# A change to a kernel

A Trainium2 kernel in raw Bass. Each change is traced through the code before it is run; then its result is given, and at the end why.

## The inputs

From the reference program:

~~~python
D_MODEL = 1024
BATCH = 1
SEQ = 512
DEPTH = 2
N_HEADS = D_MODEL // 128
HEAD_DIM = 64
ATTN_W = N_HEADS * 2 * HEAD_DIM
CONV_CH = D_MODEL
CONV_K = 31
D_FF = ((8 * D_MODEL // 3 + 255) // 256) * 256
NUM_BUCKETS = 32
MAX_DISTANCE = 128
Q_BLOCK = 128
N_BRANCH = 2
MIX_IN = 3 * ATTN_W + 2 * CONV_CH + N_BRANCH * D_MODEL
N_MOD = 9
EPS = 1e-6
kernel_name = "hybrid_diffattn_conformer_conv_macaron_adaln"
_drawn_inputs = setup_inputs
def setup_inputs(seed: int = 0) -> dict:
    key = jax.random.key(seed)
    ks = jax.random.split(key, 32)
    def nrm(k, shape, scale):
        return jax.random.normal(k, shape, jnp.float32) * scale
    def gain(k, shape):
        return 1.0 + 0.05 * jax.random.normal(k, shape, jnp.float32)
    L, D = DEPTH, D_MODEL
    return {
        "x": nrm(ks[0], (BATCH, SEQ, D), 1.0),
        "c": nrm(ks[1], (BATCH, D), 1.0),
        "ffn1_norm": gain(ks[2], (L, D)),
        "ffn1_w_in": nrm(ks[3], (L, D, 2 * D_FF), D ** -0.5),
        "ffn1_w_out": nrm(ks[4], (L, D_FF, D), D_FF ** -0.5),
        "mix_norm": gain(ks[5], (L, D)),
        "w_mix_in": nrm(ks[6], (L, D, MIX_IN), D ** -0.5),
        "lambda_q1": nrm(ks[7], (L, HEAD_DIM), 0.1),
        "lambda_k1": nrm(ks[8], (L, HEAD_DIM), 0.1),
        "lambda_q2": nrm(ks[9], (L, HEAD_DIM), 0.1),
        "lambda_k2": nrm(ks[10], (L, HEAD_DIM), 0.1),
        "subln_gain": gain(ks[11], (L, 2 * HEAD_DIM)),
        "w_attn_branch": nrm(ks[12], (L, ATTN_W, D), ATTN_W ** -0.5),
        "conv_dw": nrm(ks[13], (L, CONV_K, CONV_CH), CONV_K ** -0.5),
        "conv_dw_bias": nrm(ks[14], (L, CONV_CH), 0.02),
        "conv_ln_gain": gain(ks[15], (L, CONV_CH)),
        "conv_ln_bias": nrm(ks[16], (L, CONV_CH), 0.02),
        "w_conv_branch": nrm(ks[17], (L, CONV_CH, D), CONV_CH ** -0.5),
        "w_mix_out": nrm(ks[18], (L, D, D), D ** -0.5),
        "ffn2_norm": gain(ks[19], (L, D)),
        "ffn2_w_in": nrm(ks[20], (L, D, 2 * D_FF), D ** -0.5),
        "ffn2_w_out": nrm(ks[21], (L, D_FF, D), D_FF ** -0.5),
        "ada_w": nrm(ks[22], (L, D, N_MOD * D), 0.5 * D ** -0.5),
        "ada_b": nrm(ks[23], (L, N_MOD * D), 0.02),
        "rel_bias": nrm(ks[24], (N_HEADS, NUM_BUCKETS), 0.5),
        "final_norm": gain(ks[25], (D,)),
    }
def setup_inputs(seed=0):
    import zlib
    import numpy as np
    out = dict(_drawn_inputs(seed))
    spreads = {}
    factors = {'ffn1_norm': 5.051,
     'mix_norm': 4.316,
     'lambda_q1': 5.259,
     'lambda_k1': 59.56,
     'lambda_q2': 8.0,
     'lambda_k2': 8.0,
     'subln_gain': 6.356,
     'conv_dw_bias': 8.0,
     'conv_ln_gain': 6.245,
     'conv_ln_bias': 28.801,
     'ffn2_norm': 5.474}
    for name, (base, spread) in spreads.items():
        noise = np.random.default_rng([zlib.crc32(name.encode()), seed]).standard_normal(out[name].shape)
        drawn = base * np.exp(spread * noise) if base else spread * noise
        out[name] = __import__('jax').numpy.asarray(drawn.astype(out[name].dtype))
    for name, factor in factors.items():
        out[name] = (out[name] * factor).astype(out[name].dtype)
    return out
~~~

## The kernel

This version passes the check below. Parts that the changes do not touch are left out, as marked.

~~~python
import math
from contextlib import ExitStack
import numpy as np
import concourse.bass as bass
from concourse import mybir
from concourse.bass import ds
F32 = mybir.dt.float32
F32R = mybir.dt.float32r
ACT = mybir.ActivationFunctionType
ALU = mybir.AluOpType
P = 128
D = 1024
TOK = 512
DEPTH = 2
HEADS = D // 128
HD = 64
CK = 31
# ... lines 18 to 23 left out
KT = D // P
FT = FF // P
QB = TOK // P
# ... lines 27 to 34 left out
ROWS_MAX = 4
# ... lines 36 to 38 left out
PH_USES = dict(ffn1_in=FT, ffn1_out=KT // 2, mix=3 * HEADS, gb=KT // 2, ab=KT // 2, brb=KT // 2, mo=KT // 2, ffn2_in=FT, ffn2_out=KT // 2)
def starts(sizes):
    out, at = {}, 0
# ... lines 42 to 46 left out
USE0, USES = starts(PH_USES)
AUXN = 3 + HEADS + 2
AUX_NORM = (0, 1, AUXN - 1)
# ... lines 50 to 53 left out
UNITS = 3 * KT + HEADS + KT
UNIT_NORM = (0, KT, UNITS - KT)
UNIT_HEAD, UNIT_LN = 2 * KT, 2 * KT + HEADS
ZERO_FFN1, ZERO_CONV, ZERO_LN, ZERO_MO, ZERO_FFN2, ZEROS = 1, 2, 3, 4, 5, 5
LN_MEAN, LN_VAR = 2, 4
SPLIT_AFTER = (1, 3)
LN_UNITS = {4: (0, 1), 5: (2, 3), 6: (4, 5, 6), 7: (7,)}
PC_NORM = (0, 8, 16)
# ... lines 62 to 67 stand in the diff
    n = np.maximum(dist, 0)
    exact = BUCKETS // 2
    nf = np.maximum(n, 1).astype(np.float32)
# ... lines 71 to 79 left out
def build(nc, a, onehot, out):
    ctx = ExitStack()
    names = {}
    def sem(name):
        if name not in names:
            names[name] = ctx.enter_context(nc.semaphore(name))
        return names[name]
    place = [(nc.sbuf_base + 31) // 32 * 32]
    def at(name, shape, dt, offset=None):
        size = int(np.prod(shape[1:])) * 4
        if offset is None:
            offset = place[0]
            place[0] += (size + 31) // 32 * 32
        assert offset + size <= nc.sbuf_usable_end - 64, name
        return nc.alloc_sbuf_tensor_at(name, shape, dt, offset=offset)
    KB = 1024
    X = at("x_res", [P, KT, TOK], F32)
    h0 = place[0]
    HHI = at("h_hi", [P, KT, TOK], F32R)
    HLO = at("h_lo", [P, KT, TOK], F32R)
    r0 = place[0]
    place[0] += 96 * KB
    raw = [at(f"w_raw{s}", [P, 8, P], F32) for s in range(2)]
    whi = [at(f"w_hi{s}", [P, 8, P], F32R) for s in range(2)]
    wlo = [at(f"w_lo{s}", [P, 8, P], F32R) for s in range(2)]
# ... lines 105 to 111 stand in the diff
               for i in range(4)]
    acc0 = place[0]
    ACC = at("ada_acc", [P, D], F32)
    mr0 = place[0]
    MR = at("mod_rows", [P, TOK], F32)
    ACCH = at("ada_acc_hi", [P, D], F32R, raw_at)
    ACCL = at("ada_acc_lo", [P, D], F32R, raw_at + 4 * KB)
    SELR = at("row_select_r", [P, 64 + ROWS_MAX - 1], F32R)
    SEL = at("row_select", [P, 64 + ROWS_MAX - 1], F32)
    BT = at("bias_tile", [P, TOK], F32)
    ident = at("ident", [P, P], F32)
    invd = at("inv_d", [P, P], F32)
    PT = at("params", [P, DEPTH * PC], F32)
    PT2 = at("params2", [P, 2 * KT], F32)
    CA = at("c_act", [P, KT], F32)
# ... lines 127 to 132 stand in the diff
    spare = at("spare", [P, 1], F32)
    eps = at("eps", [P, 1], F32)
    root_warm = at("root_warm", [P, 1], F32)
# ... lines 136 to 145 left out
    AOHI = at("ao_hi", [P, KT, TOK], F32R, r0)
    AOLO = at("ao_lo", [P, KT, TOK], F32R, r0 + 16 * KB)
# ... lines 148 to 153 left out
    QT = at("q_t", [P, TOK], F32, ph)
    KTT = at("k_t", [P, TOK], F32, ph + 2 * KB)
    VT = at("v_t", [P, TOK], F32, ph + 4 * KB)
    OT = at("o_t", [P, TOK], F32, mr0)
    V = at("v", [P, QB, P], F32, ph + 6 * KB)
    WT = at("weights_t", [P, QB, TOK], F32, ph + 8 * KB)
    GB = at("gate_b", [P, KT, TOK], F32, ph)
    CLO = at("conv_lo", [P, KT, TOK], F32R, ph + 16 * KB)
    PR = [[at(f"probs{par}_{m}", [P, (3 + par) * P], F32, ph + 16 * KB + par * 3 * KB + m * (3 + par) * 512)
# ... lines 163 to 165 left out
    CAB = [at(f"conv_part{i}", [P, TOK], F32, z0 + 2176 + 2 * KB * i) for i in range(2)]
    ADA0 = at("ada_first", [P, KT, 2 * D], F32, r0)
    XS = at("x_rows", [P, QB, D], F32, r0 + 64 * KB)
    s0 = r0 + 80 * KB
    PV = [at(f"param_rows{l}", [P, P], F32, s0 + 512 * l) for l in range(DEPTH)]
    PV2 = at("param_rows2", [P, P], F32, s0 + 1024)
    OH = at("onehot_sb", [P, TOK + P], F32, s0 + 1536)
    TBR = at("table_rows", [P, BUCKETS], F32, s0 + 4096)
# ... lines 174 to 180 stand in the diff
    bank = [ctx.enter_context(nc.psum_tensor(f"bank{i}", [P, TOK], F32)) for i in range(8)]
    G = bank[0:2]
    S = bank[2:4]
    TP = bank[4:6]
    O = bank[6]
    AUX = bank[7]
    ROW_BANKS = ((O, AUX), (TP[1], TP[0]))
# ... lines 188 to 193 left out
    AOHI2, AOLO2, CW2 = flat(AOHI), flat(AOLO), flat(CW)
# ... lines 195 to 202 left out
    w_ada = a["ada_w"].rearrange("l (k p) f -> p (l k) f", p=P)
# ... lines 204 to 207 left out
    w_used = [sem(f"w_used{s}") for s in range(2)]
    acc_read = [sem(f"acc_read{b}") for b in range(2)]
    @block.sync
    def _(sp):
        def slab(pair, slot, src, n=8):
# ... lines 213 to 226 left out
        for l in range(DEPTH):
            pair = l * PAIRS
# ... lines 229 to 248 left out
        for half in range(2):
            for t in range(QB):
                sp.wait_ge(sem("y_ready"), (half + 1) * KT // 2)
                c0 = half * (D // 2)
                sp.dma_start(out[0, t * P:(t + 1) * P, c0:c0 + D // 2], YO[:, t, c0:c0 + D // 2]).then_inc(sem("y_out"), 16)
        sp.wait_ge(sem("y_out"), 16 * 2 * QB)
# ... lines 255 to 257 left out
    def _(pool):
        pool.memset(ident[:, :], 0.0).then_inc(sem("ident0"), 1)
        pool.memset(invd[:, :], 1.0 / D).then_inc(sem("consts"), 1)
        pool.memset(eps[:, :], EPS).then_inc(sem("consts"), 1)
        pool.memset(SEL[:, :], 0.0).then_inc(sem("sel0"), 1)
        pool.wait_ge(sem("sel0"), 1)
        pool.memset(SEL[:, ROWS_MAX - 1:ROWS_MAX], 1.0).then_inc(sem("consts"), 1)
# ... lines 265 to 272 stand in the diff
                    pool.wait_ge(sem("mod_summed"), seq + 1)
                else:
# ... lines 275 to 281 stand in the diff
            with pool.Fori(0, CHUNKS_IN[0]) as g:
                ada_chunk(l, g + 2, l * NMOD + g)
            with pool.Fori(0, CHUNKS_OUT) as g:
                ada_chunk(l, g + (2 + CHUNKS_IN[0]), l * NMOD + CHUNK_SEQ["ffn1_out"] + g)
            if l + 1 < DEPTH:
                with pool.Fori(0, CHUNKS_IN[1]) as g:
                    pool.wait_ge(acc_read[1], l * USES + USE0["mo"])
# ... lines 289 to 292 left out
    def _(act):
        def w_hi_part(pair, slot, n=8):
            act.wait_ge(w_raw[slot], (pair + 1) * 16)
            act.wait_ge(w_used[slot], pair)
            act.activation(whi[slot][:, 0:n, :], raw[slot][:, 0:n, :], ACT.Copy).then_inc(w_hi[slot], 1)
        def root(aux, unit, scale=1.0):
# ... lines 299 to 302 left out
        def unit_split(u, b, first, hi, func, scale, bias):
            act.wait_ge(sem("unit_t"), u + 1)
            act.wait_ge(sem("unit_lo"), u if first else u - 1)
            act.activation(F[b][:, :], T[b][:, :], func, bias=bias, scale=scale).then_inc(sem("unit_f"), 1)
            act.activation(hi, T[b][:, :], func, bias=bias, scale=scale).then_inc(sem("unit_hi"), 1)
# ... lines 308 to 310 left out
        def norm_units(l, k, pair):
            root(l * AUXN + AUX_NORM[k], l * UNITS + UNIT_NORM[k])
            for j in range(KT):
# ... lines 314 to 317 left out
                if j in SPLIT_AFTER:
                    w_hi_part(pair + 1, SPLIT_AFTER.index(j))
        def plain_hi(n, j):
            act.wait_ge(sem("ac_ready"), n + 1)
            act.activation(tile(HHI2, j), tile(X2, j), ACT.Copy, scale=AC[:, n % 3, ds(j, 1)]).then_inc(sem("plain_hi"), 1)
        def square_x(bank_use, t, n8, j):
            act.wait_ge(acc_read[t], bank_use + 1)
            act.wait_ge(sem("ssum_add"), n8 + j)
# ... lines 326 to 352 stand in the diff
            if h == len(BR):
                act.wait_ge(sem("br_again"), 16)
            act.activation(BR[h % len(BR)][:, 0:TOK], ROW_BANKS[h % 2][0][:, :], ACT.Copy).then_inc(sem("br_part"), 1)
            act.activation(BR[h % len(BR)][:, TOK:TOK + P], ROW_BANKS[h % 2][1][:, 0:P], ACT.Copy).then_inc(sem("br_copied"), 1)
            act.wait_ge(sem("br_copied"), h + 1)
            act.wait_ge(sem("br_part"), h + 1)
# ... lines 359 to 372 stand in the diff
            act.dma_start(BT[:, :], src).then_inc(sem("bt_in"), 16)
        load_bias_tile(0)
        for l in range(DEPTH):
            for w in range(2):
                n_in, n_out = f"ffn{w + 1}_in", f"ffn{w + 1}_out"
                norm_units(l, 2 * w, l * PAIRS + PAIR0[n_in])
                act.wait_ge(sem("first_gate"), l * 2 + w + 1)
                act.activation(T[0][:, :], F[1][:, :], ACT.Tanh, scale=0.5).then_inc(sem("g_tanh"), 1)
                act.wait_ge(sem("first_s"), l * 2 + w + 1)
                act.activation(SHI[:, 0, :], F[0][:, :], ACT.Copy).then_inc(sem("s_hi"), 1)
                with act.Fori(1, FT) as i:
                    p = l * PAIRS + PAIR0[n_in] + i
                    u = l * USES + USE0[n_in] + i
                    w_hi_part(p + 1, 0)
                    act.wait_ge(acc_read[0], u)
                    act.activation(T[0][:, :], G[0][:, :], ACT.Tanh, scale=0.5).then_inc(sem("g_tanh"), 1)
                    w_hi_part(p + 1, 1)
                    act.wait_ge(acc_read[1], u + 1)
                    act.activation(tile(SHI2, i), F[0][:, :], ACT.Copy).then_inc(sem("s_hi"), 1)
# ... lines 392 to 398 stand in the diff
                            plain_hi(l * 3 + 1 + 2 * w, i * 2 + m // 3)
                if w == 1:
                    continue
                norm_units(l, 1, l * PAIRS + PAIR0["mix"])
                def weights(i, hh):
                    act.wait_ge(sem("t_ready"), hh * 4 + (QB - i))
                    act.activation(WT[:, 0:i + 1, i * P:(i + 1) * P],
                                   TP[i % 2][:, 0:(i + 1) * P].rearrange("p (j t) -> p j t", t=P),
                                   ACT.Copy).then_inc(sem("wt_ready"), 1)
                def head_output(hh):
                    act.wait_ge(sem("o_ready"), hh + 1)
                    act.activation(OT[:, :], O[:, :], ACT.Copy).then_inc(sem("o_copied"), 1)
                    act.activation(SQ[:, :], O[:, :], ACT.Square).then_inc(sem("o_read"), 1)
                def mix(h, first):
# ... lines 413 to 415 left out
                    def exps(i):
                        par, si, n = i % 2, hh * 4 + (QB - 1 - i), (i + 1) * P
                        for m in range(2):
                            act.wait_ge(sem("max_done"), si * 2 + (m + 1))
                            act.activation(PR[par][m][:, 0:n], PR[par][m][:, 0:n], ACT.Exp, bias=nmx[:, par, m:m + 1],
                                           scale=-1.0, accum_out=rsum[:, par, m:m + 1]).then_inc(sem("exp_done"), 1)
                    def first_map(i):
                        par, si, n = i % 2, hh * 4 + (QB - 1 - i), (i + 1) * P
                        act.wait_ge(sem("inv_ready"), si + 1)
                        act.activation(PR[par][0][:, 0:n], PR[par][0][:, 0:n], ACT.Copy,
                                       scale=rinv[:, par, 0:1]).then_inc(sem("first_scaled"), 1)
# ... lines 427 to 467 left out
                for j in range(KT):
# ... lines 469 to 479 left out
                    if j < KT // 2:
                        act.activation(GB[:, 2 * j + 1, :], G[1][:, :], ACT.Tanh, scale=0.5).then_inc(acc_read[1], 1)
                    if j == 0:
                        unit_hi(l * UNITS + UNIT_HEAD + HEADS - 1, 0, AOHI[:, HEADS - 1, :])
                    if j == LN_MEAN:
                        act.wait_ge(sem("aux_ready"), l * AUXN + AUX_MEAN + 1)
                        act.activation(F[1][:, :], AUX[:, :], ACT.Copy).then_inc(sem("aux_read"), 1)
                    if j in (LN_MEAN, LN_MEAN + 1):
                        for n in range(4 * (j - LN_MEAN), 4 * (j - LN_MEAN) + 4):
                            act.wait_ge(sem("xc_ready"), l * KT + n + 1)
                            act.wait_ge(sem("lnadd"), l * KT + n)
                            act.activation(SQ[:, :], C[:, n, :], ACT.Square).then_inc(sem("lnsq"), 1)
                    if j == LN_VAR:
                        root(l * AUXN + AUX_VAR, l * UNITS + UNIT_LN)
                    for n in LN_UNITS.get(j, ()):
                        unit_split(l * UNITS + UNIT_LN + n, n % 2, n == 0, CHI[:, n, :], ACT.Silu,
                                   PT[:, ds(l * PC + PC_LNG + n, 1)], PT[:, ds(l * PC + PC_LNB + n, 1)])
                with act.Fori(0, KT // 2) as i:
                    for t in range(2):
                        w_hi_part(l * PAIRS + PAIR0["brb"] + i + 1, t)
                        act.wait_ge(sem("merged"), l * KT + i * 2 + (t + 1))
# ... lines 501 to 507 stand in the diff
        for j in range(KT):
            act.wait_ge(sem("yt_ready"), j + 1)
            act.activation(YO[:, :, j * P:(j + 1) * P], TP[j % 2][:, :].rearrange("p (t c) -> p t c", c=P), ACT.Copy)\
# ... lines 511 to 513 left out
    def _(dve):
        def w_lo_part(pair, slot, n=8):
            dve.wait_ge(w_hi[slot], pair + 1)
            dve.tensor_tensor(wlo[slot][:, 0:n, :], raw[slot][:, 0:n, :], whi[slot][:, 0:n, :].bitcast(F32),
                              ALU.subtract).then_inc(w_lo[slot], 1)
        def clear_sum():
            dve.memset(SSUM[:, :], 0.0).then_inc(sem("ssum_clear"), 1)
# ... lines 521 to 533 left out
        def unit_lo(u, b, lo, hi, shift=None):
# ... lines 535 to 561 left out
        def shift_columns(l, k):
            n = l * 3 + k
            sh = MODC[:, l * (NMOD * KT) + 3 * k * KT:l * (NMOD * KT) + (3 * k + 1) * KT]
            dve.tensor_copy(SHP[:, k, :, 0], sh).then_inc(sem("shift_parts"), 1)
            dve.wait_ge(sem("shift_parts"), 2 * n + 1)
            dve.tensor_tensor(SHP[:, k, :, 1], sh, SHP[:, k, :, 0].bitcast(F32), ALU.subtract).then_inc(sem("shift_parts"), 1)
        def plain_lo(n, j):
            dve.wait_ge(sem("plain_hi"), n * KT + j + 1)
            dve.scalar_tensor_tensor(out=tile(HLO2, j), in0=tile(X2, j), scalar=AC[:, n % 3, ds(j, 1)],
                                     in1=tile(HHI2, j).bitcast(F32), op0=ALU.mult, op1=ALU.subtract).then_inc(sem("plain_lo"), 1)
# ... lines 572 to 575 left out
        def add_square(n8, j):
            dve.wait_ge(sem("sq_ready"), n8 + j + 1)
            dve.wait_ge(sem("ssum_add"), n8 + j)
            dve.tensor_tensor(SSUM[:, :], SSUM[:, :], SQ[:, :], ALU.add).then_inc(sem("ssum_add"), 1)
# ... lines 580 to 595 left out
        def mod_rows(turn):
            dve.wait_ge(sem("mod_summed"), turn + 1)
            dve.wait_ge(sem("mod_turned"), turn)
            dve.tensor_copy(MR[0:64, :], O[0:64, :]).then_inc(sem("mod_copied"), 1)
        def mod_columns(layer, hc, rows, turn):
            dve.wait_ge(sem("mod_turned"), turn + 1)
            dve.tensor_tensor(MODC[:, ds(layer * (NMOD * KT) + hc * 4, rows * 4)], O[:, 0:rows * 4],
                              PT[:, ds(layer * PC + PC_ADA + hc * 4, rows * 4)], ALU.add).then_inc(sem("modc_ready"), 1)
        def scale_columns(l, k):
            return dve.scalar_tensor_tensor(out=AC[:, k, :], in0=MODC[:, ds(l * (NMOD * KT) + (3 * k + 1) * KT, KT)],
                                            scalar=1.0, in1=PT[:, ds(l * PC + PC_NORM[k], KT)], op0=ALU.add, op1=ALU.mult)
        def gate_columns(l, k):
            return dve.tensor_scalar(GC[:, k, :], MODC[:, ds(l * (NMOD * KT) + (3 * k + 2) * KT, KT)],
                                     0.5 if k == 1 else 0.25, None, ALU.mult)
        dve.memset(TB[BUCKETS:BUCKETS + 1, :], FAR).then_inc(sem("tb_rows"), 1)
        clear_sum()
        sum_cleared(1)
        dve.wait_ge(sem("ptp_ready"), 1)
# ... lines 614 to 654 stand in the diff
            dve.scalar_tensor_tensor(out=nlam[:, l:l + 1], in0=lam_exp[:, 2 * l + 1:2 * l + 2], scalar=lam_init,
                                     in1=lam_exp[:, 2 * l:2 * l + 1], op0=ALU.subtract, op1=ALU.subtract)\
                .then_inc(sem("lam_ready"), 1)
            dve.tensor_scalar(subg[:, l:l + 1], PT[:, l * PC + PC_SUB:l * PC + PC_SUB + 1], 1.0 - lam_init, None,
                              ALU.mult).then_inc(sem("lam_ready"), 1)
        dve.wait_ge(sem("lam_ready"), 2 * DEPTH)
        for l in range(DEPTH):
            for w in range(2):
                n_in, n_out = f"ffn{w + 1}_in", f"ffn{w + 1}_out"
# ... lines 664 to 666 left out
                dve.tensor_scalar(F[1][:, :], F[1][:, :], wshift[:, 0:1], None, ALU.add).then_inc(sem("first_gate"), 1)
                dve.wait_ge(sem("first_gate"), f + 1)
                dve.wait_ge(sem("g_tanh"), f * FT + 1)
                dve.scalar_tensor_tensor(out=T[1][:, :], in0=T[0][:, :], scalar=1.0, in1=F[1][:, :],
                                         op0=ALU.add, op1=ALU.mult).then_inc(sem("first_t"), 1)
                dve.wait_ge(sem("first_t"), f + 1)
                dve.scalar_tensor_tensor(out=F[0][:, :], in0=SQ[:, :], scalar=wshift[:, 1:2], in1=T[1][:, :],
                                         op0=ALU.add, op1=ALU.mult).then_inc(sem("first_s"), 1)
# ... lines 675 to 712 left out
                if w and chunks:
                    dve.wait_ge(sem("modc_ready"), (l + 1) * NMOD + 1)
                    scale_columns(l + 1, 0).then_inc(sem("ac_ready"), 1)
                    shift_columns(l + 1, 0)
                    dve.wait_ge(sem("ac_ready"), l * 3 + 4)
                if w == 0:
                    dve.wait_ge(sem("modc_ready"), l * NMOD + CHUNKS_IN[0] + 1)
                    scale_columns(l, 1)
                    gate_columns(l, 0).then_inc(sem("ac_ready"), 1)
                    shift_columns(l, 1)
                    dve.wait_ge(sem("ac_ready"), l * 3 + 2)
                clear_sum()
                with dve.Fori(0, KT // 2) as i:
                    for m in range(6):
                        p = l * PAIRS + PAIR0[n_out] + i * 3 + m // 2
                        if w == 0:
                            seq = l * NMOD + CHUNK_SEQ[n_out] + i
                            if m == 5:
                                mod_rows(seq + 1)
                            for k in OUT_STEPS[m][:1]:
                                ada_step(seq, k)
                        if m % 3 == 2:
# ... lines 735 to 741 stand in the diff
                        if w == 0:
                            for k in OUT_STEPS[m][1:]:
                                ada_step(seq, k)
                            if m == 3:
                                chunk_parts(seq)
                    if w == 0:
                        mod_columns(l, i * 2 + (4 + 2 * CHUNKS_IN[0]), 2, seq + 1)
# ... lines 749 to 751 left out
                dve.wait_ge(sem("modc_ready"), l * NMOD + CHUNKS_IN[0] + CHUNKS_OUT + 1)
# ... lines 753 to 755 left out
                g.then_inc(sem("ac_ready"), 1)
# ... lines 757 to 765 left out
                            dve.wait_ge(sem("cw_ready"), DEPTH)
# ... lines 767 to 906 left out
                with dve.Fori(0, KT // 2) as i:
                    for t in range(2):
                        j = i * 2 + t
                        w_lo_part(l * PAIRS + PAIR0["brb"] + i + 1, t)
                        if t == 0:
                            dve.wait_ge(acc_read[1], l * USES + USE0["brb"] + i)
                        dve.scalar_tensor_tensor(out=T[t][:, :], in0=tile(GB2, j), scalar=1.0, in1=G[t][:, :],
                                                 op0=ALU.add, op1=ALU.mult).then_inc(acc_read[t], 1)
                        dve.wait_ge(acc_read[t], l * USES + USE0["brb"] + i + 1)
                        dve.wait_ge(sem("m_lo"), l * KT + j)
                        dve.tensor_tensor(F[t][:, :], tile(GA2, j), T[t][:, :], ALU.add).then_inc(sem("merged"), 1)
# ... lines 918 to 920 left out
                clear_sum()
                with dve.Fori(0, KT // 2) as i:
                    for t in range(2):
# ... lines 924 to 930 stand in the diff
        for j in range(KT):
            dve.wait_ge(sem("unit_lo"), DEPTH * UNITS)
            if j >= 2:
                dve.wait_ge(sem("yt_ready"), j - 1)
            dve.scalar_tensor_tensor(out=T[j % 2][:, :], in0=X[:, j, :], scalar=PT2[:, j:j + 1], in1=RSTD[:, :],
                                     op0=ALU.mult, op1=ALU.mult).then_inc(sem("unit_t"), 1)
    @block.tensor
    def _(pe):
        def slab(pair, slot, acc, hi, lo, k0=0, n=8, first=True, last=True, ready=None, at=()):
            pe.wait_ge(w_hi[slot], pair + 1)
            pe.wait_ge(w_lo[slot], pair + 1)
            for k in range(n):
                if ready:
                    ready(k0 + k)
                if k in at:
                    at[k]()
                wh, wl = whi[slot][:, k, :], wlo[slot][:, k, :]
                pe.matmul(acc, wh, hi[:, k0 + k, :], start=first and k == 0, stop=False)
# ... lines 949 to 955 stand in the diff
                    at[k]()
                for slot, n in ((1, k - lag), (0, k)):
                    if not 0 <= n < KT:
                        continue
                    if n == 0:
                        pe.wait_ge(w_hi[slot], pair + 1)
                        pe.wait_ge(w_lo[slot], pair + 1)
                    if slot == 0:
                        ready(n)
# ... lines 965 to 985 stand in the diff
        def mean(aux, src):
# ... lines 987 to 996 stand in the diff
            mm.then_inc(sem("mod_summed"), 1)
        def mod_sum_parts(turn):
            pe.wait_ge(sem("acc_parts"), turn)
            pe.wait_ge(sem("modc_ready"), turn)
            for r in range(2):
                one = SELR[:, ROWS_MAX - 1 - r:ROWS_MAX - 1 - r + 64]
                pe.matmul(O[0:64, :], one, ACCH[:, r * TOK:(r + 1) * TOK], start=(r == 0), stop=False)
                mm = pe.matmul(O[0:64, :], one, ACCL[:, r * TOK:(r + 1) * TOK], start=False, stop=(r == 1))
            mm.then_inc(sem("mod_summed"), 1)
        def mod_turn(turn, rows):
            pe.wait_ge(sem("mod_copied"), turn + 1)
            for q in range(4):
                mm = pe.matmul(O[:, q:4 * rows:4], MR[0:64, q * P:(q + 1) * P], ident[0:64, 0:rows], start=True, stop=True)
            mm.then_inc(sem("mod_turned"), 1)
# ... lines 1011 to 1049 stand in the diff
                n_in, n_out = f"ffn{w + 1}_in", f"ffn{w + 1}_out"
                def ffn_tile(i):
                    p = l * PAIRS + PAIR0[n_in] + i
                    u = l * USES + USE0[n_in] + i
                    pe.wait_ge(acc_read[0], u)
                    slab(p, 0, G[0][:, :], HHI, HLO)
# ... lines 1056 to 1085 left out
                def turn_weights(i, hh):
# ... lines 1087 to 1092 left out
                    for j in range(i + 1):
                        mm = pe.transpose(TP[i % 2][:, j * P:(j + 1) * P], PR[i % 2][0][:, j * P:(j + 1) * P], ident[:, :])
                    mm.then_inc(sem("t_ready"), 1)
                def values(hh):
                    pe.wait_ge(sem("wt_ready"), hh * 4 + 4)
                    pe.wait_ge(sem("o_read"), hh)
                    for j in range(QB):
                        mm = pe.matmul(O[:, j * P:TOK], V[:, j, :], WT[:, j, j * P:TOK], start=(j == 0), stop=(j == QB - 1))
# ... lines 1101 to 1104 left out
                def mix(h, first):
# ... lines 1106 to 1108 left out
                    def scores(i):
                        si, n = hh * 4 + (QB - 1 - i), (i + 1) * P
                        pe.wait_ge(sem("max_done"), si * 2)
                        for m in range(2):
                            mm = pe.matmul(S[m][:, 0:n], QT[m * HD:(m + 1) * HD, i * P:(i + 1) * P],
                                           KTT[m * HD:(m + 1) * HD, 0:n], start=True, stop=True)
                        mm.then_inc(sem("s_ready"), 1)
                    def turn_v():
                        pe.wait_ge(acc_read[0], b + 2)
                        pe.wait_ge(sem("wt_ready"), hh * 4)
                        for j in range(QB):
                            mm = pe.transpose(TP[0][:, j * P:(j + 1) * P], VT[:, j * P:(j + 1) * P], ident[:, :])
# ... lines 1121 to 1172 left out
                with pe.Fori(0, KT // 2) as i:
                    for t in range(2):
                        pe.wait_ge(acc_read[t], l * USES + USE0["brb"] + i)
                        slab(l * PAIRS + PAIR0["brb"] + i, t, G[t][:, :], CHI, CLO,
                             ready=lambda k: pe.wait_ge(sem("unit_lo"), l * UNITS + UNIT_LN + k + 1))
                with pe.Fori(0, KT // 2) as i:
                    for t in range(2):
# ... lines 1180 to 1186 stand in the diff
                pe.wait_ge(sem("y_ready"), j - 1)
            for t in range(QB):
                mm = pe.transpose(TP[j % 2][:, t * P:(t + 1) * P], T[j % 2][:, t * P:(t + 1) * P], ident[:, :])
            mm.then_inc(sem("yt_ready"), 1)
    ctx.close()
NAMES = ["x", "c", "ffn1_norm", "ffn1_w_in", "ffn1_w_out", "mix_norm", "w_mix_in", "lambda_q1", "lambda_k1",
         "lambda_q2", "lambda_k2", "subln_gain", "w_attn_branch", "conv_dw", "conv_dw_bias", "conv_ln_gain",
# ... lines 1194 to 1211 left out
~~~

## The check

Each version is built for the chip and then run in the instruction-level simulator with its race detector on. The run must end, and the outputs must be finite and agree with the reference within bounds. A version can fail by a data race, a semaphore race, a deadlock, NaN or inf, wrong values, a read of memory that it has not written, or a refusal by the build. The simulator fills memory that was never written with NaN and refuses most reads of bytes that still belong to an earlier tile.

## Change 1, to the kernel above

~~~diff
--- before.py
+++ after.py
@@ -62,6 +62,7 @@
 PC_DWB, PC_LNG, PC_LNB, PC_SUB, PC_ADA = 24, 32, 40, 48, 49
 PC = PC_ADA + NMOD * KT
 DVE_TAPS = CK
+BIAS_FIRST = 3
 def bias_selection():
     x = np.arange(TOK + P)
     dist = (TOK - 1) - x
@@ -105,7 +106,9 @@
     SQ = at("squares", [P, TOK], F32)
     SSUM = at("running_sum", [P, TOK], F32)
     RSTD = at("rstd", [P, TOK], F32)
+    t0 = place[0]
     T = [at(f"scaled{i}", [P, TOK], F32) for i in range(2)]
+    JUNK = [at(f"row_junk{i}", [P, D], F32, t0 + i * 4 * KB) for i in range(2)]
     F = [at(f"full{i}", [P, TOK], F32) for i in range(2)]
     raw_at = place[0]
     ada_raw = [at(f"ada_raw{i}", [P, D], F32, None if i < 2 else r0 + 2 * FT * TOK * 4 + (i - 2) * 4 * KB)
@@ -127,6 +130,7 @@
     MODC = at("modulation", [P, DEPTH * NMOD * KT], F32)
     AC = at("norm_scale", [P, 3, KT], F32)
     GC = at("gates", [P, 3, KT], F32)
+    row_sq = at("row_squares", [P, QB], F32)
     SHP = at("shift_parts", [P, 3, KT, 2], F32R)
     wshift = at("w_shift", [P, 2], F32)
     CW = at("conv_taps", [P, DEPTH * HEADS, CK], F32)
@@ -174,7 +178,7 @@
     TB = at("table_t", [P, HEADS], F32, s0 + 4224)
     TBX = at("table_wide", [P, HEADS, P], F32, s0 + 4256)
     LV = at("lambda_rows", [P, DEPTH, 4, HD], F32, s0 + 8352)
-    ACC0 = at("ada_acc_first", [P, 2 * D], F32, h0 + 16 * KB)
+    ACC0 = at("ada_acc_first", [P, 2 * D], F32, raw_at)
     BR = [at(f"bias_row{i}", [P, TOK + P], F32, h0 + (8 if i < 3 else 24) * KB + 2560 * (i % 3)) for i in range(6)]
     CWR = at("tap_rows", [P, DEPTH, D], F32, h0)
     YO = at("y_rows", [P, QB, D], F32, r0)
@@ -265,8 +269,14 @@
         pool.wait_ge(sem("ident0"), 1)
         pool.affine_select(out=ident[:, :], in_=ident[:, :], compare_op=ALU.not_equal, fill=1.0, base=0,
                            pattern=[[-1, P]], channel_multiplier=1).then_inc(sem("consts"), 1)
-        for k in range(KT):
-            pool.dma_start(ADA0[:, k, :], w_ada[:, k, 0:2 * D]).then_inc(sem(f"ada0_in{k}"), 16)
+        for part in (1, 0):
+            for k in range(KT):
+                cut = slice(part * D, (part + 1) * D)
+                pool.dma_start(ADA0[:, k, cut], w_ada[:, k, cut]).then_inc(sem(f"ada0_{('shift', 'scale')[part]}{k}"), 16)
+        for l in range(DEPTH):
+            for n, name in enumerate(("lambda_q1", "lambda_k1", "lambda_q2", "lambda_k2")):
+                pool.dma_start(LV[:, l, n, :], bass.AP(a[name].tensor, l * HD, [[0, P], [1, HD]]))\
+                    .then_inc(sem("lambda_in"), 16)
         def ada_chunk(layer, m, seq):
             for k in range(KT):
                 if k < 4:
@@ -275,7 +285,7 @@
                     pool.wait_ge(sem("ada_step"), seq * KT + (k - 3))
                 pool.dma_start(ada_raw[k % 4][:, :], w_ada[:, ds(layer * KT + k, 1), ds(m * D, D)].rearrange("p o f -> p (o f)"))\
                     .then_inc(sem(f"ada_in{k % 4}"), 16)
-        pool.wait_ge(sem("ada0_step"), KT)
+        pool.wait_ge(sem("ada0_step"), 2 * KT)
         pool.wait_ge(sem("lam_dots"), 2 * DEPTH)
         pool.wait_ge(sem("br_ready"), HEADS)
         for l in range(DEPTH):
@@ -326,27 +336,14 @@
             act.activation(SQ[:, :], tile(X2, j), ACT.Square).then_inc(sem("sq_ready"), 1)
         act.dma_start(PV2[KT:2 * KT, :], a["c"][0, :].rearrange("(r c) -> r c", c=P)).then_inc(sem("rows2_in"), 16)
         act.dma_start(PV2[0:KT, :], a["final_norm"].rearrange("(r c) -> r c", c=P)).then_inc(sem("rows2_in"), 16)
-        for l in range(DEPTH):
-            act.dma_start(CWR[0:CK, l, :], a["conv_dw"][l, :, :]).then_inc(sem("taps_in"), 16)
         act.dma_start(TBR[0:HEADS, :], a["rel_bias"]).then_inc(sem("table_in"), 16)
         act.dma_start(OH[0:BUCKETS + 1, :], onehot).then_inc(sem("table_in"), 16)
         for l in range(DEPTH):
-            for n, name in enumerate(("lambda_q1", "lambda_k1", "lambda_q2", "lambda_k2")):
-                act.dma_start(LV[:, l, n, :], bass.AP(a[name].tensor, l * HD, [[0, P], [1, HD]]))\
-                    .then_inc(sem("lambda_in"), 16)
+            act.dma_start(CWR[0:CK, l, :], a["conv_dw"][l, :, :]).then_inc(sem("taps_in"), 16)
         act.wait_ge(sem("pt_ready"), 1)
         act.activation(CA[:, :], PT2[:, KT:2 * KT], ACT.Silu).then_inc(sem("ca_ready"), 1)
         act.wait_ge(sem("consts"), 4)
-        for j in range(KT):
-            act.wait_ge(sem("xp_ready"), j + 1)
-            act.activation(X[:, j, :], bank[2 + j % 2][:, :], ACT.Copy).then_inc(sem("x_ready"), 1)
-            act.wait_ge(sem("ssum_add"), j)
-            act.activation(SQ[:, :], bank[2 + j % 2][:, :], ACT.Square).then_inc(sem("sq_ready"), 1)
-        act.wait_ge(sem("tapsp_ready"), DEPTH)
-        for l in range(DEPTH):
-            act.activation(CW2[:, l * HEADS * CK:(l + 1) * HEADS * CK], G[l][:, 0:HEADS * CK], ACT.Copy)\
-                .then_inc(sem("cw_ready"), 1)
-        for h in range(HEADS):
+        def bias_row(h):
             act.wait_ge(sem("br_ready"), h + 1)
             if h >= len(BR):
                 act.wait_ge(sem(f"br_out{h % len(BR)}"), 16)
@@ -359,14 +356,30 @@
             act.dma_start(BD[h, :].rearrange("(p x) -> p x", p=P), BR[h % len(BR)][:, :]).then_inc(sem(f"br_out{h % len(BR)}"), 16)
             if h == 0:
                 act.dma_start(BD[HEADS, :].rearrange("(p x) -> p x", p=P), BR[0][:, :]).then_inc(sem("br_again"), 16)
+        for h in range(BIAS_FIRST):
+            bias_row(h)
+        for j in range(KT):
+            act.wait_ge(sem("xp_ready"), j + 1)
+            act.activation(X[:, j, :], bank[2 + j % 2][:, :], ACT.Copy).then_inc(sem("x_ready"), 1)
+        for h in range(BIAS_FIRST, HEADS):
+            bias_row(h)
+        for s in range(2):
+            w_hi_part(0, s)
+        for t in range(QB):
+            if t >= 2:
+                act.wait_ge(sem("rows_squared"), t - 1)
+            act.activation(JUNK[t % 2][:, :], XS[:, t, :], ACT.Square, accum_out=row_sq[:, t:t + 1]).then_inc(sem("rows_squared"), 1)
+        act.wait_ge(sem("tapsp_ready"), DEPTH)
+        for l in range(DEPTH):
+            act.activation(CW2[:, l * HEADS * CK:(l + 1) * HEADS * CK], G[l][:, 0:HEADS * CK], ACT.Copy)\
+                .then_inc(sem("cw_ready"), 1)
         for i in range(len(BR)):
             act.wait_ge(sem(f"br_out{i}"), 16 * len(range(i, HEADS, len(BR))))
+        act.wait_ge(sem("cw_ready"), DEPTH)
+        for j in range(KT):
+            plain_hi(0, j)
         act.wait_ge(sem("lam_dots"), 2 * DEPTH)
         act.activation(lam_exp[:, :], lam_dot[:, :], ACT.Exp).then_inc(sem("lam_exps"), 1)
-        for s in range(2):
-            w_hi_part(0, s)
-        for j in range(KT):
-            plain_hi(0, j)
         def load_bias_tile(h):
             src = BD[ds(h, 1), :]
             src = bass.AP(src.tensor, src.offset + (P - 1), [[TOK + P - 1, P], [1, TOK]])
@@ -392,7 +405,7 @@
                 with act.Fori(0, KT // 2) as i:
                     for m in range(6):
                         if m % 3 == 2:
-                            square_x(l * USES + USE0[n_out] + i, m // 3, (l * 3 + 1 + 2 * w) * KT, i * 2 + m // 3)
+                            square_x(l * USES + USE0[n_out] + i, m // 3, (l * 3 + 2 * w) * KT, i * 2 + m // 3)
                         w_hi_part(l * PAIRS + PAIR0[n_out] + i * 3 + m // 2 + 1, m % 2,
                                   OUTG[(m + 2) % 3] if m < 4 else 8)
                         if m % 3 == 2 and l * 3 + 1 + 2 * w < DEPTH * 3:
@@ -501,7 +514,7 @@
                         act.activation(tile(MHI2, i * 2 + t), F[t][:, :], ACT.Copy).then_inc(sem("m_hi"), 1)
                 with act.Fori(0, KT // 2) as i:
                     for t in range(2):
-                        square_x(l * USES + USE0["mo"] + i, t, (l * 3 + 2) * KT, i * 2 + t)
+                        square_x(l * USES + USE0["mo"] + i, t, (l * 3 + 1) * KT, i * 2 + t)
                         w_hi_part(l * PAIRS + PAIR0["mo"] + i + 1, t)
                         plain_hi(l * 3 + 2, i * 2 + t)
         root(DEPTH * AUXN, DEPTH * UNITS)
@@ -614,41 +627,56 @@
         dve.tensor_copy(PT2[:, :], O[:, 0:2 * KT]).then_inc(sem("pt_ready"), 1)
         dve.wait_ge(sem("consts"), 4)
         dve.tensor_copy(SELR[:, :], SEL[:, :]).then_inc(sem("selr"), 1)
-        acc = ACC0[:, :]
-        dve.wait_ge(sem("ca_ready"), 1)
-        for j in range(KT):
-            add_square(0, j)
         dve.wait_ge(sem("tbp_ready"), 1)
         dve.tensor_scalar(TB[0:BUCKETS, :], TP[0][0:BUCKETS, 0:HEADS], -1.0, None, ALU.mult).then_inc(sem("tb_rows"), 1)
         dve.wait_ge(sem("tb_rows"), 2)
         dve.tensor_copy(TBX[0:BUCKETS + 1, :, :], TB[0:BUCKETS + 1, :].unsqueeze(2).to_broadcast([BUCKETS + 1, HEADS, P]))\
             .then_inc(sem("tbx_ready"), 1)
+        def first_step(part, k):
+            acc, cut = ACC0[:, part * D:(part + 1) * D], slice(part * D, (part + 1) * D)
+            n = (1 - part) * KT + k
+            dve.wait_ge(sem(f"ada0_{('shift', 'scale')[part]}{k}"), 16)
+            if k == 0:
+                dve.tensor_scalar(acc, ADA0[:, 0, cut], CA[:, 0:1], None, ALU.mult).then_inc(sem("ada0_step"), 1)
+                return
+            dve.wait_ge(sem("ada0_step"), n)
+            dve.scalar_tensor_tensor(out=acc, in0=ADA0[:, k, cut], scalar=CA[:, k:k + 1], in1=acc,
+                                     op0=ALU.mult, op1=ALU.add).then_inc(sem("ada0_step"), 1)
+        dve.wait_ge(sem("ca_ready"), 1)
         for k in range(KT):
-            dve.wait_ge(sem(f"ada0_in{k}"), 16)
-            if k == 0:
-                dve.tensor_scalar(acc, ADA0[:, 0, :], CA[:, 0:1], None, ALU.mult).then_inc(sem("ada0_step"), 1)
-                continue
-            dve.wait_ge(sem("ada0_step"), k)
-            dve.scalar_tensor_tensor(out=acc, in0=ADA0[:, k, :], scalar=CA[:, k:k + 1], in1=acc,
-                                     op0=ALU.mult, op1=ALU.add).then_inc(sem("ada0_step"), 1)
+            first_step(1, k)
+            if k in (4, 5):
+                l = k - 4
+                dve.wait_ge(sem("ptp_ready"), l + 2)
+                dve.tensor_copy(PT[:, l * PC:(l + 1) * PC], G[l][:, 256:256 + PC]).then_inc(sem("pt_ready"), 1)
+        w_lo_part(0, 0)
+        dve.wait_ge(sem("scale0_summed"), 1)
+        dve.tensor_copy(MR[0:64, :], O[0:64, :]).then_inc(sem("scale0_copied"), 1)
+        w_lo_part(0, 1)
+        dve.wait_ge(sem("scale0_turned"), 1)
+        dve.tensor_tensor(MODC[:, KT:2 * KT], O[:, 0:KT], PT[:, PC_ADA + KT:PC_ADA + 2 * KT], ALU.add).then_inc(sem("scale0_ready"), 1)
+        dve.wait_ge(sem("scale0_ready"), 1)
+        scale_columns(0, 0).then_inc(sem("ac_ready"), 1)
+        dve.wait_ge(sem("ac_ready"), 1)
+        first_step(0, 0)
+        for j in range(KT):
+            plain_lo(0, j)
+            if 0 < j:
+                first_step(0, j)
+            if j == 3:
+                for t in range(QB):
+                    dve.wait_ge(sem("rows_squared"), t + 1)
+                    dve.tensor_scalar(SSUM[:, t * P:(t + 1) * P], ident[:, :], row_sq[:, t:t + 1], None, ALU.mult)\
+                        .then_inc(sem("row_sums"), 1)
+        mod_rows(0)
+        mod_columns(0, 0, 2, 0)
+        dve.wait_ge(sem("modc_ready"), 1)
+        shift_columns(0, 0)
         dve.wait_ge(sem("lambda_in"), 16 * 4 * DEPTH)
         for l in range(DEPTH):
             for n in range(2):
                 dve.tensor_tensor_reduce(LV[:, l, 2 * n, :], LV[:, l, 2 * n, :], LV[:, l, 2 * n + 1, :], 1.0, 0.0,
                                          ALU.mult, ALU.add, lam_dot[:, 2 * l + n:2 * l + n + 1]).then_inc(sem("lam_dots"), 1)
-        for l in range(DEPTH):
-            dve.wait_ge(sem("ptp_ready"), l + 2)
-            dve.tensor_copy(PT[:, l * PC:(l + 1) * PC], TP[l][:, 0:PC]).then_inc(sem("pt_ready"), 1)
-        mod_rows(0)
-        mod_columns(0, 0, 4, 0)
-        dve.wait_ge(sem("modc_ready"), 1)
-        scale_columns(0, 0).then_inc(sem("ac_ready"), 1)
-        shift_columns(0, 0)
-        dve.wait_ge(sem("ac_ready"), 1)
-        for s in range(2):
-            w_lo_part(0, s)
-        for j in range(KT):
-            plain_lo(0, j)
         dve.wait_ge(sem("lam_exps"), 1)
         for l in range(DEPTH):
             lam_init = 0.8 - 0.6 * math.exp(-0.3 * l)
@@ -735,7 +763,7 @@
                             t = m // 3
                             update_x(p, m % 2, l * USES + USE0[n_out] + i, t, 2 * w, i * 2 + t)
                             sum_cleared(l * ZEROS + 1 + (ZERO_FFN2 if w else ZERO_FFN1))
-                            add_square((l * 3 + 1 + 2 * w) * KT, i * 2 + t)
+                            add_square((l * 3 + 2 * w) * KT, i * 2 + t)
                         w_lo_part(p + 1, m % 2, OUTG[(m + 2) % 3] if m < 4 else 8)
                         if m % 3 == 2 and l * 3 + 1 + 2 * w < DEPTH * 3:
                             plain_lo(l * 3 + 1 + 2 * w, i * 2 + m // 3)
@@ -924,7 +952,7 @@
                         p = l * PAIRS + PAIR0["mo"] + i
                         update_x(p, t, l * USES + USE0["mo"] + i, t, 1, i * 2 + t)
                         sum_cleared(l * ZEROS + 1 + ZERO_MO)
-                        add_square((l * 3 + 2) * KT, i * 2 + t)
+                        add_square((l * 3 + 1) * KT, i * 2 + t)
                         w_lo_part(p + 1, t)
                         plain_lo(l * 3 + 2, i * 2 + t)
         reciprocal(DEPTH * AUXN, DEPTH * RSN)
@@ -949,7 +977,7 @@
                 pe.matmul(acc, wh, lo[:, k0 + k, :], start=False, stop=False)
                 mm = pe.matmul(acc, wl, hi[:, k0 + k, :], start=False, stop=last and k == n - 1)
             mm.then_inc(w_used[slot], 1)
-        def two_slabs(pair, ready, shift=None, at={}):
+        def two_slabs(pair, ready, shift=None, at={}, late=False):
             lag = 4
             for k in range(KT + lag):
                 if k in at:
@@ -965,21 +993,33 @@
                     wh, wl, acc = whi[slot][:, n, :], wlo[slot][:, n, :], G[slot][:, :]
                     pe.matmul(acc, wh, HHI[:, n, :], start=n == 0, stop=False)
                     pe.matmul(acc, wh, HLO[:, n, :], start=False, stop=False)
-                    if shift is not None:
+                    if shift is not None and not late:
                         pe.matmul(S[slot][:, 0:2], wh, SHP[:, shift, n, :], start=n == 0, stop=False)
                         pe.matmul(S[slot][:, 0:2], wl, SHP[:, shift, n, :], start=False, stop=n == KT - 1)
                     mm = pe.matmul(acc, wl, HHI[:, n, :], start=False, stop=n == KT - 1)
                     if n == KT - 1:
-                        mm.then_inc(w_used[slot], 1)
+                        if not late:
+                            mm.then_inc(w_used[slot], 1)
                     elif shift is not None and slot == 1:
                         mm.then_inc(sem("plain_read"), 1)
+            if late:
+                mod_sum(0, ACC0, 2)
+                mod_turn(0, 2)
+                pe.wait_ge(sem("shift_parts"), 2)
+                for slot in range(2):
+                    for n in range(KT):
+                        wh, wl = whi[slot][:, n, :], wlo[slot][:, n, :]
+                        pe.matmul(S[slot][:, 0:2], wh, SHP[:, shift, n, :], start=n == 0, stop=False)
+                        mm = pe.matmul(S[slot][:, 0:2], wl, SHP[:, shift, n, :], start=False, stop=n == KT - 1)
+                    mm.then_inc(w_used[slot], 1)
         def entry(l, k, name):
             n = l * 3 + k
             for t in range(2):
                 pe.wait_ge(acc_read[t], l * USES + USE0[name])
-            pe.wait_ge(sem("shift_parts"), 2 * (n + 1))
+            if n:
+                pe.wait_ge(sem("shift_parts"), 2 * (n + 1))
             two_slabs(l * PAIRS + PAIR0[name], lambda j: pe.wait_ge(sem("plain_lo"), n * KT + j + 1), k,
-                      {3: lambda: norm_mean(l * AUXN + AUX_NORM[k], (n + 1) * KT if n else KT)})
+                      {3 if n else 8: lambda: norm_mean(l * AUXN + AUX_NORM[k], n * KT)}, late=n == 0)
             for t in range(2):
                 pe.wait_ge(acc_read[t], l * USES + USE0[name] + 1)
             two_slabs(l * PAIRS + PAIR0[name] + 1, lambda j: pe.wait_ge(sem("unit_lo"), l * UNITS + UNIT_NORM[k] + j + 1))
@@ -987,10 +1027,11 @@
             pe.wait_ge(sem("aux_read"), aux)
             pe.matmul(AUX[:, :], invd[:, :], src, start=True, stop=True).then_inc(sem("aux_ready"), 1)
         def norm_mean(aux, n8):
+            pe.wait_ge(sem("row_sums"), QB)
             pe.wait_ge(sem("ssum_add"), n8)
             mean(aux, SSUM[:, :])
         def mod_sum(turn, src, rows):
-            pe.wait_ge(sem("modc_ready"), turn)
+            pe.wait_ge(sem("ada0_step"), 2 * KT)
             for r in range(rows):
                 mm = pe.matmul(O[0:64, :], SEL[:, ROWS_MAX - 1 - r:ROWS_MAX - 1 - r + 64],
                                src[:, r * TOK:(r + 1) * TOK], start=(r == 0), stop=(r == rows - 1))
@@ -1011,39 +1052,49 @@
         pe.wait_ge(sem("consts"), 4)
         pe.wait_ge(sem("rows2_in"), 32)
         pe.transpose(O[:, 0:2 * KT], PV2[0:2 * KT, :], ident[0:2 * KT, 0:2 * KT]).then_inc(sem("ptp_ready"), 1)
-        for j in range(KT):
-            if j >= 2:
-                pe.wait_ge(sem("sq_ready"), j - 1)
-            for t in range(QB):
-                if j == 0:
-                    pe.wait_ge(sem(f"x_in{t}"), 16)
-                mm = pe.transpose(bank[2 + j % 2][:, t * P:(t + 1) * P], XS[:, t, j * P:(j + 1) * P], ident[:, :])
-            mm.then_inc(sem("xp_ready"), 1)
         pe.wait_ge(sem("table_in"), 32)
         pe.transpose(TP[0][0:BUCKETS, 0:HEADS], TBR[0:HEADS, :], ident[0:HEADS, 0:HEADS]).then_inc(sem("tbp_ready"), 1)
-        pe.wait_ge(sem("taps_in"), 16 * DEPTH)
-        for l in range(DEPTH):
-            for h in range(HEADS):
-                mm = pe.transpose(G[l][:, h * CK:(h + 1) * CK], CWR[0:CK, l, h * P:(h + 1) * P], ident[0:CK, 0:CK])
-            mm.then_inc(sem("tapsp_ready"), 1)
         pe.wait_ge(sem("tbx_ready"), 1)
-        for h in range(HEADS):
+        def bias_row(h):
             if h >= 2:
                 pe.wait_ge(sem("br_copied"), h - 1)
             wide, narrow = ROW_BANKS[h % 2]
             pe.matmul(wide[:, :], TBX[0:BUCKETS + 1, h, :], OH[0:BUCKETS + 1, 0:TOK], start=True, stop=True)
             pe.matmul(narrow[:, 0:P], TBX[0:BUCKETS + 1, h, :], OH[0:BUCKETS + 1, TOK:TOK + P], start=True, stop=True)\
                 .then_inc(sem("br_ready"), 1)
-        pe.wait_ge(sem("br_copied"), HEADS)
+        for h in range(BIAS_FIRST):
+            bias_row(h)
+        for j in range(KT):
+            if j >= 2:
+                pe.wait_ge(sem("x_ready"), j - 1)
+            for t in range(QB):
+                if j == 0:
+                    pe.wait_ge(sem(f"x_in{t}"), 16)
+                mm = pe.transpose(bank[2 + j % 2][:, t * P:(t + 1) * P], XS[:, t, j * P:(j + 1) * P], ident[:, :])
+            mm.then_inc(sem("xp_ready"), 1)
         pe.wait_ge(sem("rows_in"), 16 * 8 * DEPTH)
         for l in range(DEPTH):
-            pe.transpose(TP[l][:, 0:PC], PV[l][0:PC, :], ident[0:PC, 0:PC]).then_inc(sem("ptp_ready"), 1)
+            pe.transpose(G[l][:, 256:256 + PC], PV[l][0:PC, :], ident[0:PC, 0:PC]).then_inc(sem("ptp_ready"), 1)
+        for h in range(BIAS_FIRST, HEADS):
+            bias_row(h)
+        pe.wait_ge(sem("pt_ready"), 1 + DEPTH)
+        pe.wait_ge(sem("taps_in"), 16 * DEPTH)
+        for l in range(DEPTH):
+            for h in range(HEADS):
+                mm = pe.transpose(G[l][:, h * CK:(h + 1) * CK], CWR[0:CK, l, h * P:(h + 1) * P], ident[0:CK, 0:CK])
+            mm.then_inc(sem("tapsp_ready"), 1)
+        pe.wait_ge(sem("br_copied"), HEADS)
+        pe.wait_ge(sem("ada0_step"), KT)
+        for r in range(2):
+            mm = pe.matmul(O[0:64, :], SEL[:, ROWS_MAX - 1 - r:ROWS_MAX - 1 - r + 64],
+                           ACC0[:, D + r * TOK:D + (r + 1) * TOK], start=(r == 0), stop=(r == 1))
+        mm.then_inc(sem("scale0_summed"), 1)
+        pe.wait_ge(sem("scale0_copied"), 1)
+        for q in range(4):
+            mm = pe.matmul(O[:, q:KT:4], MR[0:64, q * P:(q + 1) * P], ident[0:64, 0:2], start=True, stop=True)
+        mm.then_inc(sem("scale0_turned"), 1)
         pe.wait_ge(sem("cw_ready"), DEPTH)
-        pe.wait_ge(sem("ada0_step"), KT)
-        mod_sum(0, ACC0, 4)
-        mod_turn(0, 4)
         pe.wait_ge(sem("selr"), 1)
-        pe.wait_ge(sem("sq_ready"), KT)
         for l in range(DEPTH):
             pe.wait_ge(sem("o_read"), l * HEADS)
             for w in range(2):
@@ -1180,7 +1231,7 @@
                         pe.wait_ge(acc_read[t], l * USES + USE0["mo"] + i)
                         slab(l * PAIRS + PAIR0["mo"] + i, t, G[t][:, :], MHI, MLO,
                              ready=lambda k: pe.wait_ge(sem("m_lo"), l * KT + k + 1))
-        norm_mean(DEPTH * AUXN, (DEPTH * 3 + 1) * KT)
+        norm_mean(DEPTH * AUXN, DEPTH * 3 * KT)
         for j in range(KT):
             pe.wait_ge(sem("unit_t"), DEPTH * UNITS + j + 1)
             if j >= 2:
~~~

### Trace

1. The hunks in order.
   - `BIAS_FIRST = 3` is new.
   - `JUNK` is two 4 KiB tiles from `t0`, and `row_sq` is [128, 4].
   - `ACC0` moves from `h0 + 16 * KB` to `raw_at`.
   - Pool: the `ADA0` loads split into scale then shift halves with 16 semaphores, the `LV` loads move here, and the wait becomes `ada0_step` 16.
   - ACT: bias rows split 3 + 5, X copies without squares, `w_hi_part(0, s)` earlier, row squares with `accum_out`, `CW` copies later, `plain_hi(0, j)` before the lambda exponentials.
   - `square_x`/`add_square` bases drop by KT.
   - DVE: `first_step`, `PT` read from `G[l]`, a separate scale path, `SSUM` built from `ident * row_sq`, then shift, then lambda.
   - PE: `late` in `two_slabs`, new `entry` and `norm_mean` waits, a reordered setup, and scale sums in O.

2. Bytes. T is 2 × 2 KiB and F follows with 2 × 2 KiB, so `JUNK[0]` covers T and `JUNK[1]` covers F. Does anyone hold T or F then? DVE first writes T in the norm units, after its own `dve.wait_ge(sem("rows_squared"), t + 1)` reached 4. DVE's first writes of F come after that wait too, and ACT touches F only behind `first_gate`, which DVE raises later. `JUNK[0]` is reused at t=2 only after `rows_squared` 1. Growth is 32 bytes for `row_sq`; the total cannot be formed.

3. `ACC0` is 8 KiB at `raw_at`, over `ada_raw[0..1]` and `ACCH`/`ACCL`. The first pool write there is `ada_chunk(0, 2, 0)` with k=0, behind `pool.wait_ge(sem("mod_summed"), seq + 1)`, value 1. That increment comes from `mod_sum(0, ACC0, 2)`, and the scale matmuls reading `ACC0[:, D:]` precede it on PE, where the Trainium skill says matmuls complete in program order. `ada_raw[2]` starts at r0 + 88 KiB and overlaps the end of TBX and LV; pool waits `br_ready` 8 and `lam_dots` 4.

4. First-step counts. Part 1 gives n = k, raising `ada0_step` to 8. Part 0 starts with n = 8: k=0 only overwrites the lower half, later j wait 9 to 15, ending at 16. PE's scale sum waits 8, and `mod_sum` waits 16. Each ADA0 half has its own DMA semaphore, awaited at 16.

5. X copies. PE at j=2 overwrites bank 2 after `x_ready` 1, at j=7 bank 3 after 6. The removed `sq_ready` waits also guarded the S banks before the shift matmuls. PE now waits `br_copied` 8, from ACT copies issued after X copy 7, and ScalarE is strict FIFO, so the S reads are over. ACT's `plain_hi(0, 0)` reads X that ACT wrote: it waits `ac_ready` 1, which descends from PE's `br_copied` 8, and so follows the X copies.

6. Does ACT read XS before it lands? ACT has no `x_in` wait, but PE waits all four `x_in{t}` at j=0 before `xp_ready`, and ACT waits `xp_ready` before the squares. Closed.

7. O bank. `PT2` is read by DVE before the `TBX` copy; PE's bias row 0 comes after `tbx_ready`. Even rows end at h=6, and PE waits `br_copied` 8 before the scale sum. DVE copies O to MR after `scale0_summed`; PE turns into O columns 0, 4 for q=0 through 3, 7 for q=3 after `scale0_copied`; DVE reads O[:, 0:8] after `scale0_turned`. The next O write, `mod_sum(0)`, waits `ada0_step` 16, all of whose shift steps follow that read on DVE. MR is rewritten by `mod_rows(0)` after `mod_summed` 1, behind the scale turn on PE.

8. G banks. PC = 49 + 72 = 121, so `256:256 + PC` ends at 377 of 512, and taps use 8 × 31 = 248. PE waits `pt_ready` 3 before the taps, hence DVE's G reads are over. ACT reads taps after `tapsp_ready` 2; PE waits `cw_ready` 2 before any slab. DVE's use of PT in the scale add follows `pt_ready` through PE and `scale0_turned`, so that same-engine read is ordered too.

9. H region. `HHI` covers `CWR` and BR 0..2. ACT waits every `br_out` (32 for 0 and 1, 16 for the rest) and `cw_ready` 2 before `plain_hi(0, 0)`. `HLO` covers BR 3..5; DVE writes there only after `plain_hi`.

10. The row-sum arithmetic. `row_sq[p, t]` is the sum of squares of token t·128+p. `SSUM[p, t*128+c]` is nonzero only at p=c, and the matmul with `invd` = 1/1024 sums partitions, giving the token mean square in each row. This equals the earlier result. `ident` is complete by `consts` 4, and the initial memset by `sum_cleared(1)`.

11. Square counters. FFN1 at l=0 uses base 0, mix-out 8, FFN2 16, next layer 24. The means wait n·8: 0 at the first, 8, 16, 24, and the last `DEPTH * 3 * KT` = 48, which is the total of six phases of eight. The first relies on `row_sums` 4 instead. Consistent.

12. Late path and deadlock. PE's slab waits `plain_lo` 1..8; at k=8 it waits `row_sums` 4, done by DVE at j=3 with ACT's squares issued before `plain_hi`. DVE's loop needs only ACT and DMA. Then PE waits `ada0_step` 16, sums, waits `mod_copied` 1 from `mod_rows(0)`, turns, and waits `shift_parts` 2 from `shift_columns(0, 0)`; DVE does not need PE's shift matmuls before that. ACT's `lam_dots` wait comes after all its `plain_hi`. Earlier, PE's `pt_ready` 3 needs DVE only to k=5, which needs `ca_ready` and DMAs. DVE's `w_lo_part(0, 0)` needs ACT's `w_hi`, issued before ACT waits for `tapsp_ready`. No cycle appears.

13. Is the late weight reuse safe? With `late`, `w_used` is raised only after the last S matmul of each slot, so `whi`/`wlo` hold pair 0 until then. `plain_read` still rises seven times. S[slot] starts with n=0 and has its own bank. The readers of S and the HHI overwrite are in lines left out; of the increments they could wait on, `w_used` comes later than before and `plain_read` stays on the same matmuls.

14. MODC shift columns are used by ACT as unit bias, presumably; the bias line is left out. ACT waits `unit_t`, which DVE raises after `mod_columns(0, 0, 2, 0)`. Scale columns 8..15 are written before `scale_columns`, behind `scale0_ready` 1. Row counts match: 2·TOK = D for each half.

15. Weighing. No fault was found in the printed lines. The riskiest new access is `ACC0` over `ada_raw`, closed by `pool.wait_ge(sem("mod_summed"), seq + 1)`; next is the removed `sq_ready` wait, closed by `pe.wait_ge(sem("br_copied"), HEADS)`. The forecast is that the version passes, with left-out lines as the remaining risk.

Verdict before the run: it passes the check (chance of passing: 83 in 100).

### Result

The version passed the check. It also gave the right result on a Trainium2 chip.

## Why change 1 passed

A near version failed with a semaphore race:

~~~text
SemaphoreRace: DVE (I-2897) waits for semaphore $120 ada0_in0 >= 16, which can be met by Pool (I-776) (incremented it to 16) and also by Pool (I-784) (incremented it to 32): on hardware the wait may pass after either.
~~~

From that version to this one:

~~~diff
--- before.py
+++ after.py
@@ -107,5 +107,7 @@
     SSUM = at("running_sum", [P, TOK], F32)
     RSTD = at("rstd", [P, TOK], F32)
+    t0 = place[0]
     T = [at(f"scaled{i}", [P, TOK], F32) for i in range(2)]
+    JUNK = [at(f"row_junk{i}", [P, D], F32, t0 + i * 4 * KB) for i in range(2)]
     F = [at(f"full{i}", [P, TOK], F32) for i in range(2)]
     raw_at = place[0]
@@ -271,5 +273,5 @@
             for k in range(KT):
                 cut = slice(part * D, (part + 1) * D)
-                pool.dma_start(ADA0[:, k, cut], w_ada[:, k, cut]).then_inc(sem(f"ada0_in{k}"), 16)
+                pool.dma_start(ADA0[:, k, cut], w_ada[:, k, cut]).then_inc(sem(f"ada0_{('shift', 'scale')[part]}{k}"), 16)
         for l in range(DEPTH):
             for n, name in enumerate(("lambda_q1", "lambda_k1", "lambda_q2", "lambda_k2")):
@@ -365,5 +367,7 @@
             w_hi_part(0, s)
         for t in range(QB):
-            act.activation(YO[:, t, :], XS[:, t, :], ACT.Square, accum_out=row_sq[:, t:t + 1]).then_inc(sem("rows_squared"), 1)
+            if t >= 2:
+                act.wait_ge(sem("rows_squared"), t - 1)
+            act.activation(JUNK[t % 2][:, :], XS[:, t, :], ACT.Square, accum_out=row_sq[:, t:t + 1]).then_inc(sem("rows_squared"), 1)
         act.wait_ge(sem("tapsp_ready"), DEPTH)
         for l in range(DEPTH):
@@ -632,5 +636,5 @@
             acc, cut = ACC0[:, part * D:(part + 1) * D], slice(part * D, (part + 1) * D)
             n = (1 - part) * KT + k
-            dve.wait_ge(sem(f"ada0_in{k}"), 16 * (2 - part))
+            dve.wait_ge(sem(f"ada0_{('shift', 'scale')[part]}{k}"), 16)
             if k == 0:
                 dve.tensor_scalar(acc, ADA0[:, 0, cut], CA[:, 0:1], None, ALU.mult).then_inc(sem("ada0_step"), 1)
@@ -994,6 +998,7 @@
                         pe.matmul(S[slot][:, 0:2], wl, SHP[:, shift, n, :], start=False, stop=n == KT - 1)
                     mm = pe.matmul(acc, wl, HHI[:, n, :], start=False, stop=n == KT - 1)
-                    if n == KT - 1 and not late:
-                        mm.then_inc(w_used[slot], 1)
+                    if n == KT - 1:
+                        if not late:
+                            mm.then_inc(w_used[slot], 1)
                     elif shift is not None and slot == 1:
                         mm.then_inc(sem("plain_read"), 1)
~~~

The easiest place to break was the split of each `ADA0` load into a scale half and a shift half, `ADA0[:, k, cut]`, both issued from Pool with no wait between them. What keeps it right is one semaphore per half and per `k`: `.then_inc(sem(f"ada0_{('shift', 'scale')[part]}{k}"), 16)`, matched by `dve.wait_ge(sem(f"ada0_{('shift', 'scale')[part]}{k}"), 16)`. Each of the sixteen is raised by a single DMA, so 16 can only mean that half.

The near version raised `ada0_in{k}` for both halves and waited `16 * (2 - part)`: 16 for scale, 32 for shift. Its message names `ada0_in0 >= 16`, met by Pool I-776 or I-784. The ids differ by eight, which fits the loop over `KT` between the scale and shift loads of `k` = 0.

The checker's rule is that an increment the wait did not count must be ordered after the wait or after the increments that it counted; in the near version the shift half's increment was ordered after neither. The Trainium skill's DMA page gives the hardware reason: a DMA's 16 is a count of engine completions, so two DMAs in flight on one semaphore can reach it before the first has fully landed. No chip run of the near version is shown; this version gave the right result there. The diff also moves the squares' output from `YO` to `JUNK` and keeps the last `late` matmul from raising `plain_read`; the message does not speak of those lines.

The trace in hindsight. The forecast was right. Step 4 decided it with "Each ADA0 half has its own DMA semaphore, awaited at 16", though it did not spell out the shared-count hazard, and step 15 ranked other places as riskier. Step 7 is false in "`PT2` is read by DVE": `dve.tensor_copy(PT2[:, :], O[:, 0:2 * KT])` reads O and writes `PT2`; its ordering argument for O stands. Step 12 is incomplete in "which needs `ca_ready` and DMAs": at k = 4 and 5 DVE also waits `ptp_ready` 2 and 3, which PE raises before its own `pt_ready` wait, so there is still no cycle. The counts recompute: `ada0_step` 8 then 16, G columns 377 and 248, square total 48, seven `plain_read` increments. Step 13 left the readers of S and the HHI overwrite to unprinted lines, and step 14 guessed the unit bias ("presumably"). The simulator pass settles those doubts for the simulator, and the chip run gave the right result.

To carry over. When one DMA load is split into parts that are in flight together and awaited one by one, check that each part has its own semaphore rather than higher thresholds on a shared one, because a mixed count can meet the lower wait.
